# A change to a kernel

A Trainium2 kernel in Tile. Each change is traced through the code before it is run; then its result is given, and at the end why.

## The inputs

From the reference program:

~~~python
D_MODEL = 1024
BATCH = 1
SEQ = 512
DEPTH = 2
GRID_W = 64
NORM_EPS = 1e-6
NA_HEADS = 8
NA_HEAD_DIM = 64
NA_WIDTH = NA_HEADS * NA_HEAD_DIM
NA_KH_MAX = 8
NA_KW = 16
SSD_D_INNER = D_MODEL
SSD_HEAD_DIM = 64
SSD_HEADS = SSD_D_INNER // SSD_HEAD_DIM
SSD_GROUPS = 4
SSD_STATE = 128
SSD_CONV = 4
SSD_CHUNK = 128
SSD_CONV_DIM = SSD_D_INNER + 2 * SSD_GROUPS * SSD_STATE
DT_MIN = 0.001
DT_MAX = 0.1
EVEN_SPLITS = [NA_WIDTH, 2 * NA_WIDTH, 3 * NA_WIDTH,
               3 * NA_WIDTH + SSD_D_INNER,
               3 * NA_WIDTH + SSD_D_INNER + SSD_CONV_DIM]
EVEN_IN_WIDTH = 3 * NA_WIDTH + SSD_D_INNER + SSD_CONV_DIM + 2 * SSD_HEADS
EVEN_MIX_WIDTH = NA_WIDTH + SSD_D_INNER
GQA_HEADS = 16
GQA_KV_HEADS = 4
GQA_HEAD_DIM = 64
GQA_Q_WIDTH = GQA_HEADS * GQA_HEAD_DIM
GQA_KV_WIDTH = GQA_KV_HEADS * GQA_HEAD_DIM
ODD_IN_WIDTH = GQA_Q_WIDTH + 2 * GQA_KV_WIDTH
ROPE_THETA = 10000.0
Q_BLOCK = 128
FFN_HIDDEN = -(-8 * D_MODEL // (3 * 256)) * 256
N_ODD = DEPTH // 2
~~~

The reference program's inputs, by name, type and shape:

~~~text
x: float32 [1, 512, 1024]
even_mix_norm: float32 [1, 1024]
even_w_in: float32 [1, 1024, 4640]
na_q_norm: float32 [1, 64]
na_k_norm: float32 [1, 64]
na_rel_bias: float32 [1, 8, 15, 31]
ssd_conv_w: float32 [1, 4, 2048]
ssd_conv_b: float32 [1, 2048]
ssd_dt_bias: float32 [1, 2, 16]
ssd_A_log: float32 [1, 2, 16]
ssd_D: float32 [1, 16]
ssd_out_norm: float32 [1, 1024]
even_w_out: float32 [1, 1536, 1024]
odd_mix_norm: float32 [1, 1024]
odd_w_qkv: float32 [1, 1024, 1536]
gqa_q_norm: float32 [1, 64]
gqa_k_norm: float32 [1, 64]
odd_w_out: float32 [1, 1024, 1024]
ffn_norm: float32 [2, 1024]
ffn_w13: float32 [2, 1024, 5632]
ffn_w2: float32 [2, 2816, 1024]
~~~

## The kernel

This version passes the check below. Parts that the changes do not touch are left out, as marked.

~~~python
from contextlib import ExitStack
import numpy as np
import concourse.bass as bass
import concourse.tile as tile
from concourse import mybir
from concourse._compat import with_exitstack
F32 = mybir.dt.float32
F32R = mybir.dt.float32r
AF = mybir.ActivationFunctionType
ALU = mybir.AluOpType
AX = mybir.AxisListType
PSUM = bass.MemoryType.PSUM
DRAM = bass.MemoryType.DRAM
P = 128
S = 512
D = 1024
KB = D // P
EPS = 1e-6
GRID_W = 64
ROWS = S // GRID_W
NA_H = 8
NA_KW = 16
HD = 64
SSD_H = 16
SSD_G = 4
RG = SSD_H // SSD_G
NCH = 4
FFN_HIDDEN = 2816
HB = FFN_HIDDEN // P
GQ_H = 16
GQ_KV = 4
NEG = -1.0e30
NA_WIN = ((0, 1), (1, 2), (2, 3), (0, 3))
W2_SPLIT = (8, 8, 6)
NSLOT = 12
SCRATCH = 1024
SHIFT = 72
PB, HLB = 6, 4
WARM = 10
WR, WH, WL = 2, 3, 3
LNEXP = "natural_log_exp_and_others"
_VEC = [("g_even", 8), ("g_ffn0", 8), ("g_odd", 8), ("g_ffn1", 8), ("conv_w", 64), ("conv_b", 16),
        ("out_norm", 8), ("dskip", 8), ("na_q", 1), ("na_k", 1), ("gq_q", 2), ("gq_k", 2),
        ("a_log", 32), ("dt_b", 32)]
VOFF = {}
_o = 0
for _n, _w in _VEC:
    VOFF[_n] = _o
    _o += _w
NVEC = _o
_CST = [("ident", 128), ("ones", 128), ("le", 128), ("ge", 128), ("bo64", 128), ("bo32", 128), ("sel", 2)]
COFF = {}
_o = 0
for _n, _w in _CST:
    COFF[_n] = _o
    _o += _w
NCST = _o
@with_exitstack
def encoder_kernel(ctx: ExitStack, tc: tile.TileContext, xt, vec, cst, rope, nab, w_v, w_qk, w_dt, w_ssd,
                   w_o0, w_t0, w_fa, w_fb, w_kv, w_gv, w_gq, w_o1, out):
    nc = tc.nc
    V, A, G, T = nc.vector, nc.scalar, nc.gpsimd, nc.tensor
    kp = ctx.enter_context(tc.tile_pool(name="kp", bufs=1))
    xpool = ctx.enter_context(tc.tile_pool(name="xpool", bufs=KB))
    sp = ctx.enter_context(tc.tile_pool(name="sp", bufs=NSLOT))
    xgpool = ctx.enter_context(tc.tile_pool(name="xgpool", bufs=2 * KB))
    wsp = ctx.enter_context(tc.tile_pool(name="wsp", bufs=1))
    sm = ctx.enter_context(tc.tile_pool(name="sm", bufs=3))
    dp = ctx.enter_context(tc.tile_pool(name="dp", bufs=1, space=DRAM))
    pp = ctx.enter_context(tc.tile_pool(name="pp", bufs=1, space=PSUM))
    V.memset(sm.tile([P, SHIFT], F32, name="shift", tag="shift", bufs=1)[:, 0:1], 0.0)
    BANKS = {"p": 2, "x": 1, "s": 2, "t": 2, "c": 1}
    turns = {"p": ["p", "p", "x"]}
    def bank(name, tag="p"):
        if tag in turns:
            turns[tag].append(turns[tag].pop(0))
            tag = turns[tag][-1]
        return pp.tile([P, S], F32, name=name, tag=f"p{tag}", bufs=BANKS[tag])
    def slot(name, dt=F32):
        return sp.tile([P, S], dt, name=name, tag="s")
    def xslot(name, dt=F32):
        return xpool.tile([P, S], dt, name=name, tag="x")
    def xgslot(name):
        return xgpool.tile([P, S], F32R, name=name, tag="xg")
    def laner(pool):
        def lane(name, tag, bufs, dt=F32, cols=S):
            return pool.tile([P, cols], dt, name=name, tag=tag, bufs=bufs)
        return lane
    def small(name, cols, bufs=3, parts=P, dt=F32):
        return sm.tile([parts, cols], dt, name=name, tag=f"sm_{name}", bufs=bufs)
    def f(ap):
        return ap.bitcast(F32)
    cstt = kp.tile([P, NCST], F32, name="cstt")
    vect = kp.tile([P, NVEC], F32, name="vect")
    epst = kp.tile([P, 1], F32, name="epst")
    V.memset(epst, EPS)
    def cs(n, w=None):
        o = COFF[n]
        return cstt[:, o:o + (w or dict(_CST)[n])]
    def vc(n, i=0, w=1):
        o = VOFF[n] + i
        return vect[:, o:o + w]
    ident, ones = cs("ident"), cs("ones")
    ones_r = kp.tile([P, P], F32R, name="ones_r")
    def sum_rows(ps, sq, name, eng=V):
        hi, lo = slot(f"{name}_qh", F32R), slot(f"{name}_ql", F32R)
        A.activation(hi, sq, AF.Copy)
        eng.tensor_tensor(lo, sq, f(hi), ALU.subtract)
        T.matmul(ps, ones_r, lo, start=True, stop=False)
        T.matmul(ps, ones_r, hi, start=False, stop=True)
    def load_w(src, cols, name, eng=None):
        hi = wsp.tile([P, 1024], F32R, name=f"{name}_h", tag="wh", bufs=WH)
        lo = wsp.tile([P, 1024], F32R, name=f"{name}_l", tag="wl", bufs=WL)
        raw = wsp.tile([P, 1024], F32, name=f"{name}_r", tag="wr", bufs=WR)[:, 0:cols]
        nc.sync.dma_start(raw, src)
        A.activation(hi[:, 0:cols], raw, AF.Copy)
        (eng or V).tensor_tensor(lo[:, 0:cols], raw, f(hi)[:, 0:cols], ALU.subtract)
        return hi, lo
    def mm3(ps, w, wc, x, xc, first, last, wn=P):
        (wh, wl), (xh, xl) = w, x
        a, b = slice(wc, wc + wn), xc
        T.matmul(ps, wl[:, a], xh[:, b], start=first, stop=False)
        T.matmul(ps, wh[:, a], xl[:, b], start=False, stop=False)
        T.matmul(ps, wh[:, a], xh[:, b], start=False, stop=last)
    ALL = slice(0, S)
    def stream(blocks, ahead):
        ws = []
        for n, (_, matmuls) in enumerate(blocks):
            while len(ws) < min(len(blocks), n + 1 + ahead):
                ws.append(blocks[len(ws)][0]())
            yield from matmuls(ws[n])
    def project(ps, src, xg, name, eng=None):
        w = load_w(src, 1024, name, eng)
        for k in range(KB):
            mm3(ps, w, k * P, xg[k], ALL, k == 0, k == KB - 1)
    def prep(xt, g, name, mk=xgslot):
        hi, lo = mk(f"{name}_xh"), mk(f"{name}_xl")
        A.activation(hi, xt, AF.Copy, scale=g)
        V.scalar_tensor_tensor(lo, xt, g, f(hi), ALU.mult, ALU.subtract)
        return hi, lo
    def accsq(acc, xt, name, eng=V):
        if acc is None:
            acc = slot(f"{name}_acc")
            A.activation(acc, xt, AF.Square)
            return acc
        sq = slot(f"{name}_sq")
        A.activation(sq, xt, AF.Square)
        eng.tensor_tensor(acc, acc, sq, ALU.add)
        return acc
    def rsqrt_wide(ps, inv, name):
        m = slot(f"{name}_m")
        A.activation(m, ps, AF.Identity, scale=inv, bias=epst)
        return rsqrt_tile(m, name)
    def rsqrt_tile(m, name):
        r = slot(f"{name}_r")
        t = slot(f"{name}_t")
        A.activation(r, m, AF.Ln)
        A.activation(r, r, AF.Exp, scale=-0.5)
        A.activation(t, r, AF.Square)
        V.tensor_tensor(t, t, m, ALU.mult)
        V.tensor_scalar(t, t, -0.5, 1.5, ALU.mult, ALU.add)
        V.tensor_tensor(r, r, t, ALU.mult)
        return r
    def rsqrt_small(m, r, t):
        A.activation(r, m, AF.Ln)
        A.activation(r, r, AF.Exp, scale=-0.5)
        V.tensor_tensor(t, r, r, ALU.mult)
        V.tensor_tensor(t, t, m, ALU.mult)
        V.tensor_scalar(t, t, -0.5, 1.5, ALU.mult, ALU.add)
        V.tensor_tensor(r, r, t, ALU.mult)
    def bcast_rstd(acc, name):
        ps = bank(f"{name}_ss", "c")
        sum_rows(ps, acc, name)
        return rsqrt_wide(ps, 1.0 / D, name)
    res = [None] * KB
    def even_mixer(lp):
        lane = laner(lp)
        def mixslot(name):
            return lane(name, "mix", 20, F32R)
# ... lines 180 to 183 left out
        for _ in range(WARM):
# ... lines 185 to 188 left out
        for n in range(2):
            t = lp.tile([P, 6, S], F32R, name=f"early{n}", tag="grp", bufs=3)
            early += [t[:, i] for i in range(6)]
        early += [mixslot(f"early{n}") for n in range(12, 16)]
        for k in range(KB):
# ... lines 194 to 196 left out
            if kk == 0:
                vws.append(wsp.tile([P, 1024], F32, name=f"wv{c}_r", tag="wr", bufs=WR))
# ... lines 199 to 204 left out
        for k in range(KB):
            c, kk = k // 2, k % 2
            xe.append(prep(res[k], vc("g_even", k), f"e{k}", lambda name: early.pop(0)))
            if kk == 0:
                wh = wsp.tile([P, 1024], F32R, name=f"wv{c}_h", tag="wh", bufs=WH)
                wl = wsp.tile([P, 1024], F32R, name=f"wv{c}_l", tag="wl", bufs=WL)
# ... lines 211 to 248 left out
        def v3(t):
            return t.rearrange("p (a h) -> p a h", a=4)
        def pi(t):
            return t.rearrange("p (r g c) -> p g r c", r=8, g=8, c=8)
        def cols(t):
            return t.rearrange("p (g r c) -> p g r c", r=8, g=8, c=8)
        xn = []
        def normalise(k):
            t = slot(f"n{k}")
            V.tensor_tensor(pi(t), cols(res[k]), cols(rstd), ALU.mult)
            xn.append(prep(t, vc("g_even", k), f"n{k}"))
        HALF = slice(0, 64), slice(64, 128)
        def qk_matmuls(w, name):
            qk_bank.append(bank(name))
            for k in range(KB):
                mm3(qk_bank[-1], w, k * P, xe[k], ALL, k == 0, k == KB - 1)
                yield
# ... lines 266 to 310 left out
        qk, qk_bank = {}, []
        def qk_blocks(b):
            yield lambda: load_w(w_qk[b], 1024, f"wq{b}"), lambda w: q_block(w, b)
            yield lambda: load_w(w_qk[4 + b], 1024, f"wk{b}"), lambda w: k_block(w, b)
        ctx_n = [None] * 4
# ... lines 316 to 347 left out
        def na_transposes(h):
            sts, pts = na[h], []
            for j in range(2):
                pt = bank(f"npt{h}_{j}", "t")
                for a in range(4):
                    c0 = (a % 2) * 256 + j * P
                    T.transpose(pt[:, a * P:(a + 1) * P], sts[a // 2][:, c0:c0 + P], ident)
                t = lane(f"nps{h}_{j}", "n", 8)
                if j:
                    V.tensor_copy(t, pt)
                else:
                    A.activation(t, pt, AF.Copy)
                pts.append(t)
            na[h] = pts
# ... lines 362 to 376 left out
        W = NCH * 32
# ... lines 378 to 380 left out
        cumd = dp.tile([2, 16, S], F32, name="cumd")
        ecumd = dp.tile([2, 16, S], F32, name="ecumd")
        def d3v(t):
            return t.rearrange("p (c h) -> p c h", c=NCH)
        def dt_path():
            dps = bank("dps")
            raw = wsp.tile([P, 1024], F32, name="wdt_r", tag="wr", bufs=WR)[:, 0:S]
            wdt = wsp.tile([P, 1024], F32R, name="wdt_h", tag="wh", bufs=WH)[:, 0:KB * 96]
            raw = raw.rearrange("p (k n) -> p k n", k=KB)
            w3 = wdt.rearrange("p (k n) -> p k n", k=KB)
            nc.sync.dma_start(raw, w_dt.rearrange("p (k n) -> p k n", k=KB))
            A.activation(w3[:, :, 32:96], raw, AF.Copy)
            V.tensor_tensor(w3[:, :, 0:32], raw[:, :, 0:32], f(w3[:, :, 32:64]), ALU.subtract)
            for k in range(KB):
                T.matmul(dps[0:64], wdt[:, k * 96 + 32:k * 96 + 96], xn[k][1], start=k == 0, stop=False)
                T.matmul(dps[0:64], wdt[:, k * 96:k * 96 + 64], xn[k][0], start=False, stop=k == KB - 1)
            dr = slot("dtr")
            dtmp = slot("dtmp")
            A.activation(dtmp[0:32], dps[32:64], AF.Copy)
            V.tensor_tensor(dr[0:32], dps[0:32], dtmp[0:32], ALU.add)
            d1, d2, d3, d4 = (dtmp[:, i * W:(i + 1) * W] for i in range(4))
            aa = d1
# ... lines 403 to 405 left out
            V.tensor_tensor(d3v(d1), d3v(dtp[:, 0:W]), vc("dt_b", 0, 32).unsqueeze(1).to_broadcast([P, NCH, 32]),
                            ALU.add)
            V.tensor_scalar(d2, d1, -1.0, None, ALU.mult)
            V.tensor_tensor(d2, d1, d2, ALU.max)
            A.activation(d2, d2, AF.Exp, scale=-1.0)
            V.tensor_scalar(d3, d2, 2.0, None, ALU.add)
            V.reciprocal(d3, d3)
            V.tensor_tensor(d2, d2, d3, ALU.mult)
            V.tensor_tensor(d3, d2, d2, ALU.mult)
            V.tensor_scalar(d4, d3, 2.0 / 17.0, None, ALU.mult)
            for n in (15, 13, 11, 9, 7, 5, 3):
                V.scalar_tensor_tensor(d4, d4, 2.0 / n, d3, ALU.add, ALU.mult)
            V.scalar_tensor_tensor(d4, d4, 2.0, d2, ALU.add, ALU.mult)
            V.scalar_tensor_tensor(dt, d1, 0.0, d4, ALU.max, ALU.add)
            A.activation(ea, vc("a_log", 0, 32), AF.Exp)
            V.scalar_tensor_tensor(d3v(aa), d3v(dt), -1.0, ea.unsqueeze(1).to_broadcast([P, NCH, 32]),
                                   ALU.mult, ALU.mult)
            cps = bank("cps", "t")
            T.matmul(cps[:, 0:64], cs("le"), d3v(aa)[:, :, 0:16], start=True, stop=True)
            T.matmul(cps[:, 64:128], cs("ge"), d3v(aa)[:, :, 16:32], start=True, stop=True)
            T.matmul(cps[:, 128:256], ones, aa, start=True, stop=True)
            for d in range(2):
                V.tensor_copy(d3v(cum)[:, :, d * 16:(d + 1) * 16],
                              cps[:, d * 64:(d + 1) * 64].rearrange("p (c h) -> p c h", c=NCH))
            V.tensor_scalar(ncum, cum, -1.0, None, ALU.mult)
            V.tensor_tensor(wst, cps[:, 128:256], cum, ALU.subtract)
            A.activation(wst, wst, AF.Exp)
            V.tensor_tensor(wst, wst, dt, ALU.mult)
# ... lines 434 to 443 left out
            A.activation(er[0:32], ctp[0:32], AF.Exp)
            nc.sync.dma_start(cumd.rearrange("d h n -> (d h) n"), cr[0:32])
            nc.sync.dma_start(ecumd.rearrange("d h n -> (d h) n"), er[0:32])
        ssd_out = [None] * 8
        def conv(ps, cb, o):
            A.activation(o, ps, AF.Identity, scale=vc("conv_w", cb * 4 + 2), bias=vc("conv_b", cb))
            for j in (0, 1, 3):
                a, b = max(0, 2 - j), min(S, S + 2 - j)
                V.scalar_tensor_tensor(o[:, a:b], ps[:, a + j - 2:b + j - 2], vc("conv_w", cb * 4 + j), o[:, a:b],
                                       ALU.mult, ALU.add)
        def ssd_blocks(g):
            gt = lp.tile([P, 6, S], F32, name=f"grp{g}", tag="grp", bufs=3)
            conv_cols = (8 + g, 12 + g, 2 * g, 2 * g + 1)
            def matmuls(w, i):
                ps = bank(f"g{g}_{i}")
                for k in range(KB):
                    mm3(ps, w, k * P, xn[k], ALL, k == 0, k == KB - 1)
                    yield
                if i > 3:
                    A.activation(gt[:, i], ps, AF.Copy)
                else:
                    conv(ps, conv_cols[i], gt[:, i])
                if i == 3:
                    si = A.activation(gt, gt, AF.Silu)
                    with tc.issue_after(si.ins):
                        with tc.high_priority():
                            A.preload_act_table_set(LNEXP)
                    ready[g] = gt
            for i in (4, 5, 0, 1, 2, 3):
                yield (lambda i=i: load_w(w_ssd[g * 6 + i], 1024, f"w{g}_{i}", V if g == 0 else G)), lambda w, i=i: matmuls(w, i)
        ready = {}
        def c4(t):
            return t.rearrange("p (c l) -> p c l", c=NCH)
        def ssd_group(g, gt):
            bT, cT, xT, zs = gt[:, 0], gt[:, 1], (gt[:, 2], gt[:, 3]), (gt[:, 4], gt[:, 5])
            ps = bank(f"bt{g}", "t")
            for c in range(NCH):
                T.transpose(ps[:, c * P:(c + 1) * P], bT[:, c * P:(c + 1) * P], ident)
            btok = slot(f"btok{g}")
            A.activation(btok, ps, AF.Copy)
            xtok = []
            for i in range(2):
                ps = bank(f"xt{g}_{i}", "t")
                for c in range(NCH):
                    T.transpose(ps[:, c * P:(c + 1) * P], xT[i][:, c * P:(c + 1) * P], ident)
                t = slot(f"xtok{g}_{i}")
                A.activation(t, ps, AF.Copy)
                xtok.append(t)
            ps = bank(f"cb{g}", "t")
            for c in range(NCH):
                T.matmul(ps[:, c * P:(c + 1) * P], bT[:, c * P:(c + 1) * P], cT[:, c * P:(c + 1) * P],
                         start=True, stop=True)
            cbl, cbg = slot(f"cbl{g}"), slot(f"cbg{g}")
            for t, n in ((cbl, "le"), (cbg, "ge")):
                V.tensor_tensor(c4(t), c4(ps), cs(n).unsqueeze(1).to_broadcast([P, NCH, P]), ALU.mult)
            xw = []
            for d in range(2):
                for i in range(2):
                    t = xslot(f"xw{g}_{d}_{i}")
                    h0 = d * 16 + g * RG + 2 * i
                    (V if d == 0 else G).tensor_tensor(t.rearrange("p (c h e) -> p c h e", c=NCH, h=2),
                                    xtok[i].rearrange("p (c h e) -> p c h e", c=NCH, h=2),
                                    d3v(wst)[:, :, h0:h0 + 2].unsqueeze(3).to_broadcast([P, NCH, 2, HD]), ALU.mult)
                    xw.append(t)
            H = lane(f"H{g}", "hs", 1, cols=3 * S).rearrange("p (n d h e) -> p n d h e", n=3, d=2, h=RG)
            for n in range(3):
                sps = bank(f"st{g}_{n}", "s")
                for d in range(2):
                    c = (n, 3 - n)[d]
                    for i in range(2):
                        o = d * 256 + i * P
                        T.matmul(sps[:, o:o + P], btok[:, c * P:(c + 1) * P],
                                 xw[2 * d + i][:, c * P:(c + 1) * P], start=True, stop=True)
                s5 = sps.rearrange("p (d h e) -> p d h e", d=2, h=RG)
                if n == 0:
                    A.activation(H[:, 0], s5, AF.Copy)
                    continue
                V.tensor_tensor(H[:, n], H[:, n - 1],
                                dec[:, n - 1, :, g * RG:(g + 1) * RG].unsqueeze(3).to_broadcast([P, 2, RG, HD]),
                                ALU.mult)
                V.tensor_tensor(H[:, n], H[:, n], s5, ALU.add)
            ys = []
            for i in range(2):
                yd = bank(f"yd{g}_{i}", "c")
                es = []
                for hh in range(2):
                    h = g * RG + 2 * i + hh
                    m = lane(f"m{h}", "n", 8)
                    cf, cbk = lane(f"cf{h}", "n", 8), lane(f"cb{h}", "n", 8)
                    e = cf
                    nc.sync.dma_start(cf, cumd[0, h:h + 1, :].to_broadcast([P, S]))
                    nc.sync.dma_start(cbk, cumd[1, h:h + 1, :].to_broadcast([P, S]))
                    em, mm = hh == 1, i == 1
                    def per_chunk(t):
                        return t[:, :, 16 + h:17 + h].to_broadcast([P, NCH, P])
                    if mm:
                        mb = lane(f"mb{h}", "n", 8)
                        G.tensor_tensor(c4(mb), c4(cbg), per_chunk(d3v(dt)), ALU.mult)
                    if em:
                        G.tensor_tensor(c4(cbk), c4(cbk), per_chunk(d3v(cum)), ALU.subtract)
                    for c in range(NCH):
                        cc = slice(c * P, (c + 1) * P)
                        jf, jb = c * 32 + h, c * 32 + 16 + h
                        A.activation(m[:, cc], cbl[:, cc], AF.Copy, scale=dt[:, jf:jf + 1])
                        if not mm:
                            V.scalar_tensor_tensor(m[:, cc], cbg[:, cc], dt[:, jb:jb + 1], m[:, cc],
                                                   ALU.mult, ALU.add)
                        A.activation(e[:, cc], cf[:, cc], AF.Identity, bias=ncum[:, jf:jf + 1])
                        if not em:
                            V.scalar_tensor_tensor(e[:, cc], cbk[:, cc], cum[:, jb:jb + 1], e[:, cc],
                                                   ALU.subtract, ALU.min)
                    if mm:
                        V.tensor_tensor(m, m, mb, ALU.add)
                    if em:
                        V.tensor_tensor(e, e, cbk, ALU.min)
                    A.activation(e, e, AF.Exp)
                    V.tensor_tensor(e, e, m, ALU.mult)
                    es.append(e)
                for c in range(NCH):
                    for hh, e in enumerate(es):
                        T.matmul(yd[64 * hh:64 * hh + 64, c * P:(c + 1) * P],
                                 xtok[i][:, c * P + hh * 64:c * P + hh * 64 + 64], e[:, c * P:(c + 1) * P],
                                 start=True, stop=True)
                y = slot(f"y{g}_{i}")
                V.scalar_tensor_tensor(yd, xT[i], vc("dskip", 2 * g + i), yd, ALU.mult, ALU.add)
                for d in range(2):
                    yo = bank(f"yo{g}_{i}_{d}", "t")
                    ec = lane(f"ec{g}_{i}_{d}", "nb", 2)
                    for hh in range(2):
                        h = g * RG + 2 * i + hh
                        nc.sync.dma_start(ec[64 * hh:64 * hh + 64, :], ecumd[d, h:h + 1, :].to_broadcast([64, S]))
                    for n in range(3):
                        c = n + 1 if d == 0 else 2 - n
                        T.matmul(yo[:, c * P:(c + 1) * P], H[:, n, d, 2 * i:2 * i + 2], cT[:, c * P:(c + 1) * P],
                                 start=True, stop=True)
                    rng = slice(P, S) if d == 0 else slice(0, 3 * P)
                    V.tensor_tensor(ec[:, rng], yo[:, rng], ec[:, rng], ALU.mult)
                    V.tensor_tensor(yd[:, rng], yd[:, rng], ec[:, rng], ALU.add)
                V.tensor_tensor(y, yd, zs[i], ALU.mult)
                ys.append(y)
            gs = bank(f"gs{g}", "s")
            sqs = [slot(f"gsq{g}_{i}") for i in range(2)]
            for i in range(2):
                A.activation(sqs[i], ys[i], AF.Square)
            V.tensor_tensor(sqs[0], sqs[0], sqs[1], ALU.add)
            sum_rows(gs, sqs[0], f"gs{g}")
            r = rsqrt_wide(gs, 1.0 / 256, f"gn{g}")
            for i in range(2):
                yn = slot(f"yn{g}_{i}")
                V.tensor_tensor(cols(yn), pi(ys[i]), pi(r), ALU.mult)
                ssd_out[2 * g + i] = prep(yn, vc("out_norm", 2 * g + i), f"so{g}_{i}",
                                          mixslot if g < 3 else xgslot)
        blocks = [t for b in range(4) for t in qk_blocks(b)] + list(ssd_blocks(0))
        fill = stream(blocks, 1)
        quota = (12, 12, 10, 10, 8, 8, 6, 6, 6, 6)
        steps = [0]
        def run(n):
            for _ in range(n):
                next(fill, None)
                steps[0] += 1
                if steps[0] == 96:
                    dt_path()
        run(32)
        for i in range(10):
            n = quota[i]
            cuts = (0, (n + 2) // 3, (2 * n + 2) // 3, n)
            if i < 8:
                while steps[0] < 16 * (i // 2 + 1) + 1:
                    run(1)
                na_scores(i)
            run(cuts[1])
            if i >= 2:
                na_values(i - 2)
            run(cuts[2] - cuts[1])
            if 1 <= i < 9:
                na_transposes(i - 1)
            run(cuts[3] - cuts[2])
        for g in range(SSD_G):
            if g:
                fill = stream(list(ssd_blocks(g)), 1)
            for _ in fill:
                pass
            ssd_group(g, ready[g])
        mix = ctx_n + ssd_out
        for k in range(KB):
            res[k] = xslot(f"xr{k}")
            nc.sync.dma_start(res[k], xt[k])
        for o in range(KB):
            ps = bank(f"oA{o}")
            for k, n in ((0, 5), (5, 5)):
                w = load_w(w_o0[o, :, k * P:(k + n) * P], n * P, f"wo{o}_{k}", G)
                for kk in range(n):
                    mm3(ps, w, kk * P, mix[k + kk], ALL, k + kk == 0, k + kk == 9)
            V.tensor_tensor(res[o], res[o], ps, ALU.add)
        tail(w_t0, mix[10:], "t0")
    def tail(src, blocks, name):
        ws = [load_w(src[i], 1024, f"w{name}_{i}") for i in range(2)]
        for o in range(KB):
            ps = bank(f"{name}_{o}")
            for k in range(2):
                mm3(ps, ws[o // 4], (o % 4 * 2 + k) * P, blocks[k], ALL, k == 0, k == 1)
            V.tensor_tensor(res[o], res[o], ps, ALU.add)
    def prep_all(gname, name):
        return [prep(res[k], vc(gname, k), f"{name}{k}") for k in range(KB)]
    def sumsq(name, eng=G):
        acc = None
        for k in range(KB):
            acc = accsq(acc, res[k], name, eng)
        return acc
    def ffn(layer, gname, hp):
        hlane = laner(hp)
        turns["f"] = ["p", "s", "t", "x", "s", "t", "p"]
        def fbank(name):
            return bank(name, "f")
        xg = prep_all(gname, f"f{layer}")
        hb = []
        rstd = None
        for i in range(HB):
            gp, up = fbank(f"fg{layer}_{i}"), fbank(f"fu{layer}_{i}")
            project(gp, w_fa[layer, 2 * i], xg, f"wfg{layer}_{i}")
            project(up, w_fa[layer, 2 * i + 1], xg, f"wfu{layer}_{i}")
            if i == 0:
                rstd = bcast_rstd(sumsq(f"f{layer}", V), f"fr{layer}")
            g, s = slot(f"g{layer}_{i}"), slot(f"s{layer}_{i}")
            V.tensor_tensor(g, gp, rstd, ALU.mult)
            A.activation(s, g, AF.Silu)
            V.tensor_tensor(g, up, rstd, ALU.mult)
            V.tensor_tensor(g, g, s, ALU.mult)
            hi, lo = hlane(f"hh{layer}_{i}", "h", 2 * HB, F32R), hlane(f"hl{layer}_{i}", "h", 2 * HB, F32R)
            A.activation(hi, g, AF.Copy)
            V.tensor_tensor(lo, g, f(hi), ALU.subtract)
            hb.append((hi, lo))
        for o in range(KB):
            ps = fbank(f"fo{layer}_{o}")
            k0 = 0
            for j, n in enumerate(W2_SPLIT):
                w = load_w(w_fb[layer, o, :, k0 * P:(k0 + n) * P], n * P, f"wf2{layer}_{o}_{j}")
                for k in range(n):
                    mm3(ps, w, k * P, hb[k0 + k], ALL, k0 + k == 0, k0 + k == HB - 1)
                k0 += n
            V.tensor_tensor(res[o], res[o], ps, ALU.add)
            if layer == 1:
                nc.sync.dma_start(out[o], res[o])
    def odd_mixer(op):
        lane = laner(op)
# ... lines 689 to 693 left out
        def rope_tabs(gn, name, scale=1.0):
            tabs = []
            for tab, gi in ((cost, 0), (sint, 1), (sint, 0), (cost, 1)):
                t = slot(f"{name}_tab")
                V.tensor_scalar(t, tab, vc(gn, gi), scale, ALU.mult, ALU.mult)
                tabs.append(t)
            return tabs
        def rotate(pa, pb, tabs, name):
            outs = []
            for n, (ta, tb, op) in enumerate(((tabs[0], tabs[1], ALU.subtract), (tabs[2], tabs[3], ALU.add))):
                a, b = slot(f"{name}_ra{n}"), slot(f"{name}_rb{n}")
                V.tensor_tensor(a, pa, ta, ALU.mult)
                V.tensor_tensor(b, pb, tb, ALU.mult)
                V.tensor_tensor(a, a, b, op)
                outs.append(a)
            return outs
        def sslot(name):
            return slot(name, F32R)
        def split(t, name, mk=sslot, eng=V):
            hi, lo = mk(f"{name}_sh"), mk(f"{name}_sl")
            A.activation(hi, t, AF.Copy)
            eng.tensor_tensor(lo, t, f(hi), ALU.subtract)
            return hi, lo
        def stack(dst, parts, r):
            for n, src in enumerate(parts):
                nc.sync.dma_start(f(dst)[32 * n:32 * n + 32], f(src)[32 * r:32 * r + 32])
        ktab = rope_tabs("gq_k", "kt")
        pa, pb = bank("kpa"), bank("kpb")
# ... lines 722 to 725 left out
        for n, ps in enumerate((pa, pb)):
            A.activation(ksq[n], ps, AF.Square)
        V.tensor_tensor(ksq[0], ksq[0], ksq[1], ALU.add)
        ra, rb = rotate(pa, pb, ktab, "k")
        pst = bank("orst", "c")
        for t in range(4):
            T.matmul(pst[:, t:t + 1], acc[:, t * P:(t + 1) * P], ones[:, 0:1], start=True, stop=True)
        rt, rtm, rtt = small("ort", 4, 1), small("ortm", 4, 1), small("ortt", 4, 1)
        V.tensor_scalar(rtm, pst[:, 0:4], 1.0 / D, EPS, ALU.mult, ALU.add)
        rsqrt_small(rtm, rt, rtt)
        ss = bank("oss", "c")
        T.matmul(ss, ones, acc, start=True, stop=True)
        em = slot("oem")
        V.tensor_scalar(em, ss, EPS / D, EPS * EPS, ALU.mult, ALU.add)
        def head_rstd(sq, name):
            ps = bank(f"{name}_ss", "s")
            T.matmul(ps, cs("bo32"), sq, start=True, stop=True)
            m = slot(f"{name}_m")
            V.scalar_tensor_tensor(m, ps, 1.0 / HD, em, ALU.mult, ALU.add)
            return rsqrt_tile(m, name)
        r = head_rstd(ksq[0], "ok")
# ... lines 747 to 749 left out
        for t, src in ((ka, ra), (kb_, rb)):
            A.activation(t[:, 0], src, AF.Copy)
            V.tensor_tensor(t[:, 1], src, f(t[:, 0]), ALU.subtract)
        KHL = []
        def stack_k(j):
            t = lane(f"K{j}", "kv", GQ_KV, F32R, 2 * S).rearrange("p (s n) -> p s n", s=2)
            stack(t, (ka, kb_, ka, kb_), j)
            KHL.append(t)
# ... lines 758 to 760 left out
        def ctxslot(name):
            return lane(name, "ctx", 12, F32R)
        later = []
        def after(steps, fn):
            later.append([steps, fn])
        def step(flush=False):
            for item in list(later):
                item[0] -= 1
                if flush or item[0] <= 0:
                    later.remove(item)
                    item[1]()
        def q_blocks(g, eng):
            banks = []
            def matmuls(w):
                banks.append(bank(f"q{g}_{len(banks)}"))
                for k in range(KB):
                    mm3(banks[-1], w, k * P, xg[k], ALL, k == 0, k == KB - 1)
                    yield
                sq = slot(f"oqsq{g}_{len(banks)}")
                A.activation(sq, banks[-1], AF.Square)
                sqs.append(sq)
                if len(sqs) == 2:
                    V.tensor_tensor(sqs[0], sqs[0], sqs[1], ALU.add)
                    after(4, lambda: q_finish(g, banks, sqs[0]))
# ... lines 785 to 787 left out
        def q_finish(g, banks, sq):
# ... lines 789 to 794 left out
            QS = []
# ... lines 796 to 801 left out
        def scores(i):
            h, u = divmod(i, 2)
            g, j = divmod(h, 4)
            QS = qs_of[g]
            pr = []
            for t in (2 * u, 2 * u + 1):
                sps = bank(f"os{h}_{t}", "s")
                T.matmul(sps, QS[j][:, t * P:(t + 1) * P], KHL[g][:, 1], start=True, stop=False)
                T.matmul(sps, QS[j][:, t * P:(t + 1) * P], KHL[g][:, 0], start=False, stop=True)
                mx, sums = small("omx", 1, 6), small("osum", 1, 6)
                V.tensor_reduce(mx, sps, AX.X, ALU.max, negate=True)
                p_ = lane(f"op{h}_{t}", "p", PB)
                A.activation(p_, sps, AF.Exp, bias=mx, accum_out=sums)
# ... lines 815 to 818 left out
        def transposes(i, kp):
            pr = probs[i]
            pt = bank(f"opt{i}_{kp}", "t")
            for a in range(2):
                for n in range(2):
                    T.transpose(pt[:, a * 256 + n * P:a * 256 + (n + 1) * P],
                                pr[n][:, (2 * kp + a) * P:(2 * kp + a + 1) * P], ident)
            hl = lane(f"opt{i}_{kp}", "pt", HLB, F32R, 2 * S)
            A.activation(hl[:, 0:S], pt, AF.Copy)
            V.tensor_tensor(hl[:, S:2 * S], pt, f(hl[:, 0:S]), ALU.subtract)
            trans[i, kp] = hl
        def values(i, kp):
# ... lines 831 to 834 left out
            cp = pair["cp"]
            hl = trans.pop((i, kp))
            cols = slice(u * 256, u * 256 + 256)
            for a in range(2):
                lv = vhl[2 * kp + a][:, g * P:(g + 1) * P]
                T.matmul(cp[:, cols], lv, hl[:, S + a * 256:S + (a + 1) * 256], start=kp + a == 0, stop=False)
                T.matmul(cp[:, cols], lv, hl[:, a * 256:(a + 1) * 256], start=False, stop=kp + a == 2)
            if kp + u < 2:
                return
# ... lines 844 to 846 left out
            tmp = lane(f"oct{h}", "cx", 2)
            A.activation(tmp[0:64], cp[64:128], AF.Copy)
            V.tensor_tensor(cx[64 * (j % 2):64 * (j % 2) + 64], cp[0:64], tmp[0:64], ALU.add)
            if j % 2 == 1:
                ctxb[h // 2] = split(cx, f"cx{h}", xgslot if h >= 12 else ctxslot, V if h >= 14 else G)
        def out_blocks(part):
            def matmuls(w, half):
                while ctxb[2 * part + 1] is None:
                    yield
                for o in range(4 * half, 4 * half + 4):
                    ps = bank(f"o1{part}_{o}")
                    for k in range(2):
                        mm3(ps, w, (o % 4 * 2 + k) * P, ctxb[2 * part + k], ALL, k == 0, k == 1)
                        yield
                    V.tensor_tensor(res[o], res[o], ps, ALU.add)
            for half in range(2):
                yield (lambda half=half: load_w(w_o1[part, half], 1024, f"wo{part}_{half}", G)), \
                    (lambda w, half=half: matmuls(w, half))
        def run(gen, n=None):
            for _ in (gen if n is None else range(n)):
                if n is not None:
                    next(gen, None)
                step()
        run(stream(list(q_blocks(0, V)), 1))
        wv = []
        for c in range(4):
            hi, lo = ctxslot(f"wgvh{c}"), ctxslot(f"wgvl{c}")
            if c % 2 == 0:
                raw = wsp.tile([P, 1024], F32, name=f"wgv{c}_r", tag="wr", bufs=WR)
                nc.sync.dma_start(raw, w_gv[c // 2])
            part = raw[:, c % 2 * S:(c % 2 + 1) * S]
            A.activation(hi, part, AF.Copy)
            G.tensor_tensor(lo, part, f(hi), ALU.subtract)
            wv.append((hi, lo))
        vhl = []
        for t in range(4):
            ps = bank(f"gv{t}", "s")
            for k in range(KB):
                (wh, wl), (xh, xl) = wv[k // 2], xg[k]
                ts_ = slice(t * P, (t + 1) * P)
                ws_ = slice((k % 2) * 256, (k % 2) * 256 + 256)
                T.matmul(ps[:, 0:256], xh[:, ts_], wl[:, ws_], start=k == 0, stop=False)
                T.matmul(ps[:, 0:256], xl[:, ts_], wh[:, ws_], start=False, stop=False)
                T.matmul(ps[:, 0:256], xh[:, ts_], wh[:, ws_], start=False, stop=k == KB - 1)
            vv = slot(f"gvv{t}")
            A.activation(vv[:, 0:256], ps[:, 0:256], AF.Copy, scale=rt[:, t:t + 1])
            v = lane(f"gvt{t}", "vt", 4, F32R)
            vh = v.rearrange("p (h s e) -> p h s e", h=GQ_KV, s=2)
            v4 = vv[:, 0:256].rearrange("p (h e) -> p h e", h=GQ_KV)
            A.activation(vh[:, :, 0], v4, AF.Copy)
            V.tensor_tensor(vh[:, :, 1], v4, f(vh[:, :, 0]), ALU.subtract)
            vhl.append(v)
            step(True)
        blocks = (list(q_blocks(1, G)) + list(q_blocks(2, G)) + list(q_blocks(3, G))
                  + [b for part in range(3) for b in out_blocks(part)])
        fill = stream(blocks, 2)
        run(fill, 8)
        step(True)
        for j in range(1, GQ_KV):
            stack_k(j)
        quota = (5, 5, 4) + 13 * (2,) + (3, 2, 2, 2, 2, 3, 2, 2, 2, 2, 3, 2, 2, 3, 2, 2, 3, 3, 3)
        lag_t, lag_v = 2, 3
        for i in range(32 + lag_v):
            n = quota[i]
            cuts = (0, (n + 2) // 3, (2 * n + 2) // 3, n)
            if i < 32:
                scores(i)
            run(fill, cuts[1])
            for kp in range(2):
                if 0 <= i - lag_v < 32:
                    values(i - lag_v, kp)
                if 0 <= i - lag_t < 32:
                    transposes(i - lag_t, kp)
                run(fill, cuts[kp + 2] - cuts[kp + 1])
            step()
        run(fill)
        tail(w_o1[3], ctxb[6:], "t1")
    with tc.tile_pool(name="lp", bufs=1, reuse_waits="tile") as lp:
        even_mixer(lp)
    with tc.tile_pool(name="hp0", bufs=1, reuse_waits="tile") as hp:
        ffn(0, "g_ffn0", hp)
    with tc.tile_pool(name="op", bufs=1, reuse_waits="tile") as op:
        odd_mixer(op)
    with tc.tile_pool(name="hp1", bufs=1, reuse_waits="tile") as hp:
        ffn(1, "g_ffn1", hp)
_INS = ["xt", "vec", "cst", "rope", "nab", "w_v", "w_qk", "w_dt", "w_ssd", "w_o0", "w_t0", "w_fa", "w_fb",
        "w_kv", "w_gv", "w_gq", "w_o1"]
def _tiles(w, cols=P):
    k, n = w.shape
    return np.ascontiguousarray(w.reshape(k // P, P, n // cols, cols).transpose(2, 1, 0, 3)).reshape(
        n // cols, P, (k // P) * cols)
def _out_tiles(w):
    k = w.shape[0] - 2 * P
    t = w[k:].reshape(2, P, 2, 4, P).transpose(2, 1, 3, 0, 4).reshape(2, P, 1024)
    return _tiles(w[:k]), t
def _consts():
    i = np.arange(P)
    ident = np.eye(P)
    le = i[:, None] <= i[None, :]
    ge = i[:, None] >= i[None, :]
    bo64 = (i[:, None] // 64) == (i[None, :] // 64)
    bo32 = (i[:, None] // 32) == (i[None, :] // 32)
    sel2 = (i[:, None] // 64) == np.arange(2)[None, :]
    return np.concatenate([ident, np.ones((P, P)), le, ge, bo64, bo32, sel2], 1).astype(np.float32)
def _order():
    r8 = np.arange(8)
    return (r8[None, :, None] * GRID_W + r8[:, None, None] * 8 + r8[None, None, :]).reshape(-1)
def _rope():
    t = _order()
    row = (t // GRID_W).astype(np.float32)
    col = (t % GRID_W).astype(np.float32)
    ad = HD // 2
    fr = np.power(np.float32(10000.0), -(np.arange(0, ad, 2, dtype=np.float32) / np.float32(ad))).astype(np.float32)
    ang = np.concatenate([row[:, None] * fr, col[:, None] * fr], -1).astype(np.float32)
    return np.stack([np.tile(np.cos(ang).T, (4, 1)), np.tile(np.sin(ang).T, (4, 1))]).astype(np.float32)
def _layout(x):
    a = {}
    a["xt"] = np.ascontiguousarray(x["x"][0][_order()].T).reshape(KB, P, S)
    v = {}
    col = lambda t: t.reshape(-1, P).T
# ... lines 967 to 974 left out
    v["na_q"] = np.tile(x["na_q_norm"][0], 2)[:, None]
    v["na_k"] = np.tile(x["na_k_norm"][0], 2)[:, None]
    v["gq_q"] = np.tile(x["gqa_q_norm"][0].reshape(32, 2), (4, 1))
    v["gq_k"] = np.tile(x["gqa_k_norm"][0].reshape(32, 2), (4, 1))
    v["a_log"] = np.tile(x["ssd_A_log"][0].reshape(1, 32), (P, 1))
    v["dt_b"] = np.tile(x["ssd_dt_bias"][0].reshape(1, 32), (P, 1))
    a["vec"] = np.concatenate([v[n] for n, _ in _VEC], 1)
    a["cst"] = _consts()
    a["rope"] = _rope()
    order = (7, 0, 1, 2, 3, 4, 5, 6)
    r8 = np.arange(8)
    nab = np.full((NA_H, P, 4, 256), NEG, np.float32)
    for qa in range(4):
        qg = np.array([2 * qa, 2 * qa + 1])
        rq = np.broadcast_to(r8[None, :, None], (2, 8, 8)).reshape(-1)
        cq = np.broadcast_to(qg[:, None, None] * 8 + r8[None, None, :], (2, 8, 8)).reshape(-1)
        kg = np.array([order[2 * t + n] for t in NA_WIN[qa] for n in range(2)])
        rk = np.broadcast_to(r8[None, :, None], (4, 8, 8)).reshape(-1)
        ck = np.broadcast_to(kg[:, None, None] * 8 + r8[None, None, :], (4, 8, 8)).reshape(-1)
# ... lines 994 to 1004 left out
    zt, xt_ = _tiles(w[:, 1536:2560]), _tiles(w[:, 2560:4608])
    a["w_ssd"] = np.stack([t for g in range(SSD_G) for t in
                           (xt_[8 + g], xt_[12 + g], xt_[2 * g], xt_[2 * g + 1], zt[2 * g], zt[2 * g + 1])])
    wo = x["even_w_out"][0]
    a["w_o0"], a["w_t0"] = _out_tiles(wo)
    fa = []
    for i in range(2):
# ... lines 1012 to 1016 left out
    def pairs(t):
        n = t.shape[1] // 256
        return np.ascontiguousarray(t.reshape(D, n, 4, 32, 2).transpose(0, 1, 4, 2, 3)).reshape(D, n * 256)
# ... lines 1020 to 1024 left out
def kernel(**inputs):
    import concourse.bacc as _bacc
    import concourse.tile as _tile
    from concourse.bass_utils import run_bass_kernel_spmd as _run
    nc = _bacc.Bacc("TRN2", target_bir_lowering=False, num_devices=1, dynamic_dma_scratch_size=SCRATCH)
    lay = _layout({k: np.asarray(v) for k, v in inputs.items()})
    arrays, args = {}, []
    for name in _INS:
        a = lay[name]
        arrays[f"in_{name}"] = a
        args.append(nc.dram_tensor(f"in_{name}", a.shape, F32, kind="ExternalInput").ap())
    args.append(nc.dram_tensor("out_0", (KB, P, S), F32, kind="ExternalOutput").ap())
    with _tile.TileContext(nc) as tc:
        encoder_kernel(tc, *args)
    r = _run(nc, [arrays], core_ids=[0])
# ... lines 1040 to 1042 left out
~~~

## The check

Each version is built for the chip and then run in the instruction-level simulator with its race detector on. The run must end, and the outputs must be finite and agree with the reference within bounds. A version can fail by a data race, a semaphore race, a deadlock, NaN or inf, wrong values, a read of memory that it has not written, or a refusal by the build. The simulator fills memory that was never written with NaN and refuses most reads of bytes that still belong to an earlier tile. Tile gives a tile its slot at its first write; tiles of one tag take their slots in the order in which the code first writes them, while other ready work may be reordered; a deadlock over slots is found when the kernel is built. The race detector takes semaphore waits and drains, with what follows from them, as order. Queue order serves between TensorE's matmuls and transposes, except in the row-tile case below; on another engine it does not order a compute instruction's write after an earlier compute instruction's read, whatever the distance. It also counts as data races, when nothing orders them, two engines on one PSUM bank and 32-partition quadrant, reads included; two matmuls from different row tiles of one tiling mode into one bank and quadrant; and two Pool instructions in which different Q7 cores both read or both write the same 16 partitions, the cores being counted from each operand's start partition. A wait on an engine's compute instruction covers its earlier compute instructions. Most reads of SBUF or PSUM bytes last written under another tensor's name are refused, padding included.

## Change 1, to the kernel above

~~~diff
--- before.py
+++ after.py
@@ -33,8 +33,13 @@
 NA_WIN = ((0, 1), (1, 2), (2, 3), (0, 3))
 W2_SPLIT = (8, 8, 6)
 NSLOT = 12
-SCRATCH = 1024
-SHIFT = 72
+NA_QUOTA = (12, 12, 10, 10, 8, 8, 6, 6, 6, 6)
+DT_STEP = 96
+LEAD = (12, 12, 12, 0)
+SSD_QUOTA = ((10, 8, 10, 2, 12), (10, 8, 10, 2, 12), (10, 8, 10, 2, 12), (10, 8, 10, 2, 12))
+NORM_LAG = (12, 12, 6, 14)
+SCRATCH = 2048
+SHIFT = 136
 PB, HLB = 6, 4
 WARM = 10
 WR, WH, WL = 2, 3, 3
@@ -505,6 +510,7 @@
                                     xtok[i].rearrange("p (c h e) -> p c h e", c=NCH, h=2),
                                     d3v(wst)[:, :, h0:h0 + 2].unsqueeze(3).to_broadcast([P, NCH, 2, HD]), ALU.mult)
                     xw.append(t)
+            yield 0
             H = lane(f"H{g}", "hs", 1, cols=3 * S).rearrange("p (n d h e) -> p n d h e", n=3, d=2, h=RG)
             for n in range(3):
                 sps = bank(f"st{g}_{n}", "s")
@@ -522,6 +528,7 @@
                                 dec[:, n - 1, :, g * RG:(g + 1) * RG].unsqueeze(3).to_broadcast([P, 2, RG, HD]),
                                 ALU.mult)
                 V.tensor_tensor(H[:, n], H[:, n], s5, ALU.add)
+            yield 1
             ys = []
             for i in range(2):
                 yd = bank(f"yd{g}_{i}", "c")
@@ -559,6 +566,7 @@
                     A.activation(e, e, AF.Exp)
                     V.tensor_tensor(e, e, m, ALU.mult)
                     es.append(e)
+                yield 2 + 2 * i
                 for c in range(NCH):
                     for hh, e in enumerate(es):
                         T.matmul(yd[64 * hh:64 * hh + 64, c * P:(c + 1) * P],
@@ -581,31 +589,63 @@
                     V.tensor_tensor(yd[:, rng], yd[:, rng], ec[:, rng], ALU.add)
                 V.tensor_tensor(y, yd, zs[i], ALU.mult)
                 ys.append(y)
-            gs = bank(f"gs{g}", "s")
+                if i == 0:
+                    yield 3
+            ssd_y[g] = ys
+        ssd_y = {}
+        def ssd_norm(g):
+            ys = ssd_y[g]
             sqs = [slot(f"gsq{g}_{i}") for i in range(2)]
             for i in range(2):
                 A.activation(sqs[i], ys[i], AF.Square)
             V.tensor_tensor(sqs[0], sqs[0], sqs[1], ALU.add)
-            sum_rows(gs, sqs[0], f"gs{g}")
+            hi, lo = slot(f"gs{g}_qh", F32R), slot(f"gs{g}_ql", F32R)
+            A.activation(hi, sqs[0], AF.Copy)
+            V.tensor_tensor(lo, sqs[0], f(hi), ALU.subtract)
+            yield
+            gs = bank(f"gs{g}", "s")
+            T.matmul(gs, ones_r, lo, start=True, stop=False)
+            T.matmul(gs, ones_r, hi, start=False, stop=True)
             r = rsqrt_wide(gs, 1.0 / 256, f"gn{g}")
             for i in range(2):
                 yn = slot(f"yn{g}_{i}")
                 V.tensor_tensor(cols(yn), pi(ys[i]), pi(r), ALU.mult)
                 ssd_out[2 * g + i] = prep(yn, vc("out_norm", 2 * g + i), f"so{g}_{i}",
                                           mixslot if g < 3 else xgslot)
-        blocks = [t for b in range(4) for t in qk_blocks(b)] + list(ssd_blocks(0))
-        fill = stream(blocks, 1)
-        quota = (12, 12, 10, 10, 8, 8, 6, 6, 6, 6)
-        steps = [0]
+        def out_blocks():
+            ps = {}
+            order = [(o, 0) for o in range(3)] + [(o, 8) for o in range(3)] + [(o, k) for o in range(3, KB) for k in (0, 8)]
+            for o, k in order:
+                n = 2 if k else 8
+                if not k:
+                    ps[o] = bank(f"oA{o}")
+                if bool(k) == (o < 3):
+                    if True:
+                        res[o] = xslot(f"xr{o}")
+                        nc.sync.dma_start(res[o], xt[o])
+                w = load_w(w_o0[o, :, k * P:(k + n) * P], n * P, f"wo{o}_{k}", G)
+                for kk in range(n):
+                    mm3(ps[o], w, kk * P, (ctx_n + ssd_out)[k + kk], ALL, k + kk == 0, k + kk == 9)
+                    yield
+                if k:
+                    V.tensor_tensor(res[o], res[o], ps[o], ALU.add)
+        blocks = [t for b in range(4) for t in qk_blocks(b)] + [t for g in range(SSD_G) for t in ssd_blocks(g)]
+        def both():
+            yield from stream(blocks, 1)
+            yield from out_blocks()
+        fill = both()
+        steps, later = [0], []
         def run(n):
             for _ in range(n):
                 next(fill, None)
                 steps[0] += 1
-                if steps[0] == 96:
+                if steps[0] == DT_STEP:
                     dt_path()
+                if later and steps[0] >= later[0][0]:
+                    next(later.pop(0)[1], None)
         run(32)
         for i in range(10):
-            n = quota[i]
+            n = NA_QUOTA[i]
             cuts = (0, (n + 2) // 3, (2 * n + 2) // 3, n)
             if i < 8:
                 while steps[0] < 16 * (i // 2 + 1) + 1:
@@ -619,22 +659,18 @@
                 na_transposes(i - 1)
             run(cuts[3] - cuts[2])
         for g in range(SSD_G):
-            if g:
-                fill = stream(list(ssd_blocks(g)), 1)
-            for _ in fill:
-                pass
-            ssd_group(g, ready[g])
+            while steps[0] < 64 + 48 * (g + 1) + LEAD[g]:
+                run(1)
+            for at in ssd_group(g, ready[g]):
+                run(SSD_QUOTA[g][at])
+            norm = ssd_norm(g)
+            next(norm)
+            later.append((steps[0] + NORM_LAG[g], norm))
+        while later:
+            run(1)
+        for _ in fill:
+            pass
         mix = ctx_n + ssd_out
-        for k in range(KB):
-            res[k] = xslot(f"xr{k}")
-            nc.sync.dma_start(res[k], xt[k])
-        for o in range(KB):
-            ps = bank(f"oA{o}")
-            for k, n in ((0, 5), (5, 5)):
-                w = load_w(w_o0[o, :, k * P:(k + n) * P], n * P, f"wo{o}_{k}", G)
-                for kk in range(n):
-                    mm3(ps, w, kk * P, mix[k + kk], ALL, k + kk == 0, k + kk == 9)
-            V.tensor_tensor(res[o], res[o], ps, ALU.add)
         tail(w_t0, mix[10:], "t0")
     def tail(src, blocks, name):
         ws = [load_w(src[i], 1024, f"w{name}_{i}") for i in range(2)]
@@ -922,7 +958,8 @@
         run(fill)
         tail(w_o1[3], ctxb[6:], "t1")
     with tc.tile_pool(name="lp", bufs=1, reuse_waits="tile") as lp:
-        even_mixer(lp)
+        with tc.manual_schedule(engines={mybir.EngineType.PE}):
+            even_mixer(lp)
     with tc.tile_pool(name="hp0", bufs=1, reuse_waits="tile") as hp:
         ffn(0, "g_ffn0", hp)
     with tc.tile_pool(name="op", bufs=1, reuse_waits="tile") as op:
~~~

### Trace

1. Hunks in order.
- Constants: `NA_QUOTA`, `DT_STEP`, `LEAD`, `SSD_QUOTA`, `NORM_LAG` are new. `SCRATCH` goes from 1024 to 2048, and `SHIFT` from 72 to 136 fp32 columns.
- `ssd_group` becomes a generator with yields 0, 1, 2, 3, 4. It touches tags s, x, n, nb, hs and banks t, s, c.
- `ssd_norm` is cut out of `ssd_group` as a second generator. It touches s slots, bank s, and mix or xg slots.
- `out_blocks` replaces the w_o0 loop: an 8+2 split, three banks held open, `res` tiles in tag x, weights wh/wl/wr.
- `both()` chains all qk blocks, all SSD blocks and then `out_blocks`; `run` also fires deferred norms.
- The group loop is re-timed by step counts.
- `even_mixer` runs under `tc.manual_schedule(engines={mybir.EngineType.PE})`.

2. Step counts. There are eight qk blocks of 8 yields, 64 in all, if each hidden block yields as `qk_matmuls` does. SSD adds 4 × 6 × 8 = 192, so stream blocks end at next number 256. The code after a block's last yield runs on the following next, so `ready[g] = gt` is set at next 64+48(g+1)+1: 113, 161, 209, 257. The NA part runs 32 plus a quota sum of 84, giving 116. Its guard `steps[0] < 16 * (i // 2 + 1) + 1` asks 17, 33, 49, 65 and adds nothing, since steps are 32, 56, 76, 92 there.

3. Is `ready[3]` missing, since `LEAD[3]` is 0 and the guard would stop at 256, one short of 257? Group 0 starts at 124 and adds 10+8+10+2+12 = 42, ending at 166. Group 1 starts at 172, ends at 214. Group 2 starts at 220, ends at 262. Group 3's guard is 256 but steps already read 262, so `ready[3]` has been set since 257. Groups 0 to 2 start 11 nexts after their own entries were set. No KeyError.

4. Does any norm output get used before it exists? Norm 0 is due at 166+12 = 178, norm 1 at 226, norm 2 at 268, norm 3 at 304+14 = 318 (group 3 runs 262, 272, 280, 290, 292, 304). `out_blocks` runs from 257: (0,0) at 257 to 264, (1,0) at 265 to 272, (2,0) at 273 to 280. With k=0 and n=8 they read mix 0..7, which are `ctx_n[0..3]` and `ssd_out[0..3]`, from groups 0 and 1, set by 226. Then (0,8) at 281, 282 reads mix 8 and 9, group 2's outputs, set at 268. `(ctx_n + ssd_out)` is rebuilt at each use, so later assignments are seen. Group 3's outputs go only to `tail(w_t0, mix[10:], "t0")`, after `while later`. That loop ends because `steps[0]` grows even when `fill` is empty. `ctx_n` is filled by `na_values`, left out; its last call is at i=9, step 116 or earlier. Every operand is set before use.

5. Accumulation and slicing of w_o0. k=0 takes columns 0:1024, k=8 takes 1024:1280, and `_out_tiles` makes ten 128-column blocks. Weight tiles have 1024 columns. `start` is true at index 0, `last` at index 9, each once per `ps[o]`. The sums hold the same terms.

6. Three open banks. `turns["p"]` cycles p, p, x, so any three consecutive calls take both p banks and x. oA0, oA1, oA2 hold all three from 257 to 286. Does anything ask for a fourth in that span? `ssd_group` uses t, s, c; `ssd_norm` uses s; `dps` belonged to step 96. oA3 is requested on resuming after (2,8), by which time adds for 0, 1 and 2 have been emitted. oA3 reuses oA0's place. Each group has its own 2 KiB bank, so one `first_mm` cannot clear another's bits, which the Trainium skill's PSUM page gives as the hazard of two open groups in one bank and quadrant. Closed by the cycle.

7. Banks c, s, t across yields. `yd` gets its slot at its first matmul, after yield 2 or 4; i=0's use ends at `V.tensor_tensor(y, yd, zs[i], ALU.mult)` before yield 3. No norm takes c now. Each `sps` is consumed before yield 1; `gs` is allocated, written and read by `rsqrt_wide` in one resume. Bank s has two buffers, and none is held across a yield.

8. Tag s, 12 slots: can it fill with tiles whose last use comes later in the code? While a norm is suspended it keeps `ys` (2), hi and lo: 4; `sqs` is dead. The next group's opening adds btok, two xtok, cbl, cbg: 9 live. Yield 0 of groups 1, 2 and 3 runs 172 to 182, 220 to 230 and 262 to 272, containing 178, 226 and 268. On resume hi and lo end with the gs matmuls, then m, r, t join: 2+5+3 = 10. m and t end before yn0 and yn1 need slots. The first half, at a group's end, holds ys, sqs, hi, lo: 6. Prep goes to mix or xg. The code order always finds a slot.

9. Tag x, 8 slots. xw of group 3 are four tiles written before yield 0 at 262 and last read by the state matmuls before yield 1, at 272 to 280. `res[0]` is first written at 281 through `bool(k) == (o < 3)`; for o ≥ 3 the load comes at k=0. So eight `xr` tiles follow dead xw tiles. Each `res[o]` is loaded before `V.tensor_tensor(res[o], res[o], ps[o], ALU.add)`, once per o.

10. Other pools.
- grp, 3 slots: grp2's first write is at 169, after group 0's last read at 166; grp3's is at 217, after group 1's end at 214. The lists call `lp.tile` for all groups early, but the slot is taken at first write.
- mix, 20: eight ctx tiles, if `na_values` splits four blocks, plus 12 for groups 0 to 2, and the four `early` tiles die with qk.
- xg, 16: all hold `xn`, whose last matmul is at 256; norm 3 takes four at 318.
- n, 8: at i=1 there are eight new tiles; the two `es` of i=0 were consumed before.
- hs, 1: the next H is written after the previous yo matmuls.
- wh, wl: the current and next weight are live, and three exist. `out_blocks` loads without lookahead.

11. Does fixed PE order create a cycle? Steps 4 to 10 show that executing everything in code order meets every operand and slot. PE following that order adds only edges pointing forward in it. The suspended gs matmuls come later in code than the Scalar and Vector writes of hi and lo. No cycle follows. The Trainium skill does not say how `manual_schedule` or the `high_priority` block inside it builds; nothing printed contradicts them.

12. Operand legality. hi and lo of the norm are F32R slots written by Scalar Copy and Vector subtract, as `sum_rows` did, then read against `ones_r`. GpSimd gets only SBUF operands. All full-width operands begin at partition 0, so a Pool core keeps its own 16 partitions. Matmuls here contract 128 rows, so there are no row tiles. `epst` and `vc` scalars are unchanged.

13. Closures. `i=i` binds the block index, and `g` and `gt` are local to each `ssd_blocks` call. `ssd_y`, `later`, `steps` and `ssd_norm` exist before their first call. `next(norm)` stops at the bare yield, and `next(later.pop(0)[1], None)` runs the rest.

14. Space. `shift` grows by 64 × 4 = 256 bytes per partition, and the scratch setting by 1024. The even mixer's printed pools are large: x 16, s 24, xg 32, wsp 32, mix 40, grp 36, n 16, nb 4, hs 6 KiB, 206 in all plus kp and unseen tiles. The total cannot be formed, since lp tiles lie in omitted lines, so a small risk of refusal remains. Column 0 of `shift` is written and nothing printed reads it.

15. Weighing. No printed line gives a fault. The riskiest new access is `(ctx_n + ssd_out)[k + kk]` for the group 2 outputs at 281, closed by `NORM_LAG[2]` = 6, which fires norm 2 at 268. Next come the three held p/x banks, closed by the turn cycle. The residual doubt is SBUF space and the scheduling block. The forecast is that the version will pass.

Verdict before the run: it passes the check (chance of passing: 85 in 100).

### Result

The version passed the check.

## Why change 1 passed

A near version deadlocked:

~~~text
DeadlockException: Deadlock detected!
Tile ec3_1_0_3424 (needed by I-3425, InstDMACopy from kernel.py::582) is waiting for a slot of tag 'nb' of pool 'lp' (bufs=2); all of that tag's slots are held by ec3_0_0_3296, ec3_0_1_3305.
Tile xw3_0_0_3060 (needed by I-3061, InstTensorTensor from kernel.py::509) is waiting for a slot of tag 'x' of pool 'xpool' (bufs=8); all of that tag's slots are held by xr0_2951, xr1_2953, xr2_2955, xr3_2957, xr4_2959, xr5_2961, xr6_2963, xr7_2965.
Tile wo2_8_h_3253 (needed by I-3257, InstActivation from kernel.py::121) is waiting for a slot of tag 'wh' of pool 'wsp' (bufs=3); all of that tag's slots are held by wo0_8_h_3227, wo1_8_h_3240, wo2_0_h_3152.
[cut]
~~~

From that version to this one:

~~~diff
--- before.py
+++ after.py
@@ -614,7 +614,4 @@
                                           mixslot if g < 3 else xgslot)
         def out_blocks():
-            for k in range(KB):
-                res[k] = xslot(f"xr{k}")
-                nc.sync.dma_start(res[k], xt[k])
             ps = {}
             order = [(o, 0) for o in range(3)] + [(o, 8) for o in range(3)] + [(o, k) for o in range(3, KB) for k in (0, 8)]
@@ -623,4 +620,8 @@
                 if not k:
                     ps[o] = bank(f"oA{o}")
+                if bool(k) == (o < 3):
+                    if True:
+                        res[o] = xslot(f"xr{o}")
+                        nc.sync.dma_start(res[o], xt[o])
                 w = load_w(w_o0[o, :, k * P:(k + n) * P], n * P, f"wo{o}_{k}", G)
                 for kk in range(n):
~~~

The tightest place is tag `x`: 8 slots, shared by the four `xw3` tiles of group 3 and the eight `xr` tiles.

`out_blocks` begins at next 257, inside group 2's last run (250 to 262). The near version loaded all eight `xr` there. They stay live as `res`, so they had filled the tag when group 3 came to write `xw3` at 262. Its message says so: `xw3_0_0_3060` waits for tag `x`, held by `xr0_2951` to `xr7_2965`.

The other two waits likely follow, since PE keeps code order: `wo2_0_h_3152` is not read until the `st3` matmuls that need `xw3` have run, and `ec3_0_0` and `ec3_0_1` wait on `H3`.

Here `if bool(k) == (o < 3):` delays the loads. (0,0), (1,0) and (2,0) load nothing; `xr0` to `xr2` come at nexts 281, 283 and 285, and `xr3` at 287. Group 3's state matmuls, the last readers of `xw3`, are emitted at step 272. At 281 group 3 is in the run after yield 2 (280 to 290). Each `res[o]` is still loaded before its add.

The deciding rule comes from the message and the stated slot order: a tile first written later waits for a slot when all of the tag's slots are held by earlier tiles, and if the last uses of all those holders must come after it, by data or by the fixed engine order, that closes a cycle.

On a chip. No chip run of this version is shown, and a pass in the simulator leaves that open.

The trace in hindsight. The forecast was right. Step 9 decided it: it set `xw` of group 3, "written before yield 0 at 262", against `res[0]`, "first written at 281", and found the state matmuls between them. Recounting confirms 262, 272, 280, 281 and the rest of the schedule. Only a span in step 6 is too wide: `oA1` is first written at 265 and `oA2` at 273, so the three banks are not all held from 257; its conclusion stands.

Step 10 gave `nb`, which the near message names, no count of its own. Step 2 rested on an assumed eight yields per qk block, and step 10 on the number of context tiles; both said so. Step 11 left `manual_schedule` open. The pass settles for the simulator that the space fits and that the fixed PE order builds.

To carry over. When a change interleaves a later stage into an earlier loop under a fixed engine order, find the step at which the later stage first writes each shared tag, and check that the earlier stage's remaining tiles of that tag are written and read before its long-lived tiles fill the slots.
